# A change to a kernel

A Trainium2 kernel in raw Bass. Each change is traced through the code before it is run; then its result is given, and at the end why.

## The inputs

From the reference program:

~~~python
D_MODEL = 1024
BATCH = 1
SEQ = 512
DEPTH = 2
DEC_BATCH = 1
DEC_SEQ = 32
PAST_LEN = 1024
CHUNK = 64
HEAD_DIM = 64
A_HEADS = D_MODEL // 256
A_V_DIM = 2 * HEAD_DIM
A_WIDTH = A_HEADS * A_V_DIM
R_HEADS = D_MODEL // 256
R_KEY_DIM = HEAD_DIM
R_V_DIM = HEAD_DIM
R_WIDTH = R_HEADS * R_V_DIM
C_WIDTH = D_MODEL // 4
CONV_WIDTH = 31
MIX_WIDTH = A_WIDTH + R_WIDTH + C_WIDTH
_IN_COLS = [A_HEADS * 2 * HEAD_DIM, A_HEADS * 2 * HEAD_DIM, A_WIDTH,
            R_HEADS * R_KEY_DIM, R_HEADS * R_KEY_DIM, R_WIDTH, R_WIDTH, 2 * C_WIDTH]
IN_WIDTH = sum(_IN_COLS)
IN_SPLITS = [sum(_IN_COLS[:i + 1]) for i in range(len(_IN_COLS) - 1)]
N_BUCKETS = 32
MAX_DISTANCE = 128
Q_BLOCK = 128
ROPE_BASE = 10000.0
N_EXPERTS = 16
N_GROUPS = 4
EXPERTS_PER_GROUP = N_EXPERTS // N_GROUPS
TOP_K = 2
D_EXPERT = 512
PLE_DIM = 256
ALPHA = (2 * DEPTH) ** 0.25
BETA = (8 * DEPTH) ** -0.25
LN_EPS = 1e-5
NEG_INF = -1e30
kernel_name = "hybrid_streaming_encoder_step"
~~~

The reference program's inputs, by name, type and shape:

~~~text
x_prompt: float32 [1, 512, 1024]
x_sample: float32 [1, 32, 1024]
p_prompt: float32 [2, 1, 512, 256]
p_sample: float32 [2, 1, 32, 256]
cache_k: float32 [2, 1, 1024, 4, 128]
cache_v: float32 [2, 1, 1024, 4, 128]
state_ret: float32 [2, 1, 4, 64, 64]
state_conv: float32 [2, 1, 30, 256]
ln_emb_g: float32 [1024]
ln_emb_b: float32 [1024]
rel_bias: float32 [32, 4]
w_router: float32 [1024, 16]
b_router: float32 [16]
w_in: float32 [2, 1024, 3072]
lam_q1: float32 [2, 64]
lam_k1: float32 [2, 64]
lam_q2: float32 [2, 64]
lam_k2: float32 [2, 64]
subln_g: float32 [2, 128]
dw_w: float32 [2, 31, 256]
dw_b: float32 [2, 256]
conv_ln_g: float32 [2, 256]
conv_ln_b: float32 [2, 256]
w_out: float32 [2, 1024, 1024]
ln1_g: float32 [2, 1024]
ln1_b: float32 [2, 1024]
w_exp_gate: float32 [2, 16, 1024, 512]
w_exp_up: float32 [2, 16, 1024, 512]
w_exp_down: float32 [2, 16, 512, 1024]
ln2_g: float32 [2, 1024]
ln2_b: float32 [2, 1024]
w_ple_gate: float32 [2, 1024, 1024]
b_ple_gate: float32 [2, 1024]
w_ple_proj: float32 [2, 256, 1024]
~~~

## The kernel

This version passes the check below. Parts that the changes do not touch are left out, as marked.

~~~python
from contextlib import ExitStack
import numpy as np
import concourse.bass as bass
from concourse import mybir
F32 = mybir.dt.float32
I32 = mybir.dt.int32
BF16 = mybir.dt.bfloat16
ALU = mybir.AluOpType
ACT = mybir.ActivationFunctionType
X = mybir.AxisListType.X
P = 128
D = 1024
DEPTH = 2
SEQ, DEC = 512, 32
TOK = SEQ + DEC
TILES = 5
PAST = 1024
NKEY = PAST + DEC
H = 4
# ... lines 20 to 22 left out
CH = 256
# ... lines 24 to 26 left out
KC = D // P
# ... lines 28 to 37 left out
UOUT = UPAD - (CW - 1)
# ... lines 39 to 50 left out
ROWS = [P] * 4 + [DEC]
def span(t):
    return slice(t * P, t * P + ROWS[t])
# ... lines 54 to 56 left out
MIX_AT = {t: n for n, t in enumerate(MIX_ORDER)}
# ... lines 58 to 60 left out
def bank_plan():
    keys = []
    keys += [("x0", 0, 0), ("x0", 0, 1)]
    for t in range(TILES):
        keys += [("in", 2, t)] + [("x0", t + 1, a) for a in range(2) if t + 1 < TILES]
    keys += [("hw",)]
    for g in (5, 0, 1):
        keys += [("in", g, b, half) for b in FEATURE_BLOCKS[g] for half in range(2)]
    keys += [("ktok", t) for t in range(TILES)]
    keys += [("convT", t) for t in range(TILES)] + [("tail",)] + [None] * (TILES + 1)
# ... lines 71 to 84 stand in the diff
        return [("pp", t, 0), ("pp", t, 1)]
    late = [None] * 4
    late += [("wo", 0, 0), ("wo", 0, 1), ("wo", 1, 0), ("wo", 1, 1), ("wo", 4, 0), ("wo", 4, 1), ("logit",)]
    late += turn(0) + [("wo", 2, 0)] + turn(1) + [("wo", 2, 1)] + turn(4) + [("wo", 3, 0), ("wo", 3, 1)] + turn(2)
    late += [("pT", t) for t in range(TILES)] + project(0) + turn(3)
# ... lines 90 to 96 left out
    for key in keys + late:
        if key == ("logit",):
            held, b = True, LOGIT_BANK
        elif key in placed:
            b = placed[key]
        elif key in fixed:
# ... lines 103 to 120 left out
UNIT_AT = {u: (n % SLOTS, n // SLOTS) for n, u in enumerate(UNITS)}
SLOT_USES = len(UNITS) // SLOTS
assert len(UNITS) % SLOTS == 0
BLOCK_UNITS = [("gate", 0), ("gate", 1), ("up", 0), ("up", 1), ("down", 0), ("down", 1)]
BLOCK_SLOT = {u: (BEFORE_BLOCKS + n) % SLOTS for n, u in enumerate(BLOCK_UNITS)}
UNIT_ROOM = {u: n for n, u in enumerate(BLOCK_UNITS)}
ROOTS = ["conv"] + [("att", i) for i in range(4)] + ["ret", "ret_end", "samp"]
ROOTS += [("ln1", t) for t in MIX_ORDER] + [("ln2", t) for t in range(TILES)]
ROOT_AT = {k: n for n, k in enumerate(ROOTS)}
TURNS = [(rows, t) for rows in ("conv", "ret") for t in range(TILES)]
UNITS_ATT = [(i, h) for i in range(4) for h in range(H)]
def constants():
    c = {}
    c["ident"] = np.eye(P, dtype=np.float32)
    rel = np.arange(NREL) - REL0
    n = np.abs(rel)
    nf = np.maximum(n, 1).astype(np.float32)
    large = 8 + (np.log(nf / np.float32(8)) / np.float32(np.log(16.0)) * np.float32(8)).astype(np.int32)
# ... lines 139 to 173 left out
def encoder_step(nc, a, o, c):
    ctx = ExitStack()
    with ctx:
        def sb(name, shape, dt=F32):
            return ctx.enter_context(nc.sbuf_tensor(name, list(shape), dt))
        def sem(name):
            return ctx.enter_context(nc.semaphore(name))
        psum = ctx.enter_context(nc.psum_tensor("psum", [P, 8, 512], F32))
        bank = [psum[:, i, :] for i in range(8)]
        ring = sb("ring", [P, SLOTS, 4, 512])
        x = sb("x", [P, TILES, D])
        xT = sb("xT", [P, KC, TOK])
# ... lines 186 to 188 left out
        def part(at, *shape):
# ... lines 190 to 193 left out
            elif len(shape) == 3:
                ap = ap.rearrange("p (a b c) -> p a b c", a=shape[0], b=shape[1])
            return ap, at + n
        at = 0
        qT, at = part(at, H, TOK)
        mixT = [qT[:, kc, :] for kc in range(4)] + [xT[:, kc, :] for kc in range(4, KC)]
        kT, at = part(at, H, TOK)
        v_tok, at = part(at, TILES, 512)
        samp0 = at
        rqk, at = part(at, TILES, 512)
        rvg, at = part(at, TILES, 512)
        rqkT, at = part(at, 4, TOK)
        samp1 = at
        conv_at = at
        uT, at = part(at, 2, UPAD)
        cT, at = part(at, 2, UOUT)
        zero_at = at
        pbuf, at = part(at, 3, 2, 512)
        inner = region[:, at - 3072:at - 3072 + 2560].rearrange("p (t h i) -> p t h i", t=TILES, h=4)
        soft0 = at
        pT, at = part(at, 2, 512)
        o_tok, at = part(at, 2, 512)
# ... lines 216 to 218 left out
        c_tok, at = part(at, TILES, CH)
        assert at <= 23552, at
        at = samp0 + TILES * 512
        sp, at = part(at, 2, NKEY)
        spT, at = part(at, 9, P)
        so, at = part(at, 2, P)
        assert at <= samp1
        emb_lnp, _ = part(0, 2, D)
        sg, at = part(0, 512)
        hb, at = part(at, 512)
        hT, at = part(at, 4, P)
# ... lines 230 to 233 left out
        lnp, at = part(H * TOK, 2, D)
        assert at <= H * TOK + 2048
        yg, at = part(H * TOK + 2048, TILES, 2 * D)
        yg = yg.rearrange("p b (n d) -> p b n d", n=2)
        assert at == after_back
        wp, at = part(H * TOK + 8192, 2, D)
        prow, at = part(at, TILES, PLE)
        assert at <= after_back
        plp, at = part(after_back, TILES, D)
        lnp1, _ = part(after_back, 2, D)
        ye_at = at
        ye, at = part(at, D)
        pleT, _ = part(ye_at, 2, TOK)
        at = ye_at + 2 * TOK
        bple, _ = part(at, D)
        rt, at = part(at, 24, 80)
# ... lines 250 to 252 left out
        flat = xT[:].rearrange("p c t -> p (c t)")
# ... lines 254 to 262 left out
        at = 2 * D
        b_rows, at = part(at, 3, 512)
        boh, at = part(at, NREL)
        relb, at = part(at, H)
        assert at <= zero_at
        zero, _ = part(zero_at, D)
        ident = sb("ident", [P, P])
# ... lines 270 to 272 left out
        before = sb("before", [P, P], BF16)
# ... lines 274 to 359 left out
        rkd_done = sem("rkd_done")
# ... lines 361 to 365 left out
        cln_done = sem("conv_norm_done")
        conv_act = sem("conv_act")
# ... lines 368 to 370 left out
        g_used = {3: sem("rot_input_used"), 4: sem("ret_value_used")}
# ... lines 372 to 377 left out
        pT_done = sem("probT_done")
# ... lines 379 to 381 left out
        oT_done = sem("attnT_done")
        ck_full = [sem(f"cacheT_full{i}") for i in range(2)]
        ck_done = [sem(f"cacheT_done{i}") for i in range(2)]
        mt_full = sem("mix_turn_full")
        mt_done = sem("mix_turn_done")
# ... lines 387 to 442 left out
        def slot(u):
            s = UNIT_AT[u][0] if u in UNIT_AT else BLOCK_SLOT[u]
            return ring[:, s, :, :]
        def loads(l, u):
# ... lines 447 to 452 stand in the diff
            e = sp_
            def hold(signal, count):
                e.wait_ge(signal, count)
                e.sem_inc(sp_pass, 1)
            def embed(t):
                src = a["x_prompt"][0].rearrange("(t p) d -> p t d", p=P)[:, t, :] if t < 4 else a["x_sample"][0]
                e.dma_start(x[0:ROWS[t], t, :], src).then_inc(emb_in[t], 16)
# ... lines 460 to 472 left out
            def released(l, u):
# ... lines 474 to 481 left out
                elif u[1] in FEATURE_BLOCKS:
# ... lines 483 to 491 left out
            for l in range(DEPTH):
                L = bass.ds(l, 1)
                def unit(u):
# ... lines 495 to 497 left out
                    elif n < SLOTS:
                        ring_left(l)
                    elif n < BEFORE_BLOCKS:
                        hold(*released(l, UNITS[n - SLOTS]))
                    if u[0] == "in":
                        src = one(w_in[:, L, u[2], :, u[1], :])
                    elif u[0] == "wo":
                        src = one(w_out[:, L, u[2], :, u[1], :])
                    elif u[0] == "pg":
                        src = one(w_pg[:, L, u[2], :, u[1], :])
                    else:
                        src = one((ck if u[0] == "ck" else cv)[:, L, u[1], :, :])
                    e.dma_start(slot(u), src).then_inc(w_full[UNIT_AT[u][0]], 16)
                if l > 0:
                    hold(yg_full[TILES - 1], 32 * l)
                for n, u in enumerate(UNITS[:2]):
# ... lines 514 to 516 left out
                if l == 0:
# ... lines 518 to 523 left out
                    for dst, src in consts:
                        e.dma_start(dst, src).then_inc(consts_in, 16)
# ... lines 526 to 531 left out
                for n, name in enumerate(("lam_q1", "lam_k1", "lam_q2", "lam_k2")):
# ... lines 533 to 571 left out
                def weights(name, n, le):
                    src = {"gate": wg, "up": wu, "down": wd}[name]
                    return one(src[:, le, n, :, :])
# ... lines 575 to 669 left out
        def _(pl):
# ... lines 671 to 694 left out
            for l in range(DEPTH):
                root(root_no(l, "conv"), 5)
                for i in range(4):
                    root(root_no(l, ("att", i)), 4)
                root(root_no(l, "ret"), 12)
# ... lines 700 to 740 left out
        def rows_out(pe, l, i):
            pe.wait_ge(o_done, 4 * l + i + 1 + 1)
            for h in range(H):
                m = pe.transpose(bank[6 + i % 2][:, h * P:(h + 1) * P], o_tok[:, i % 2, h * P:(h + 1) * P], ident[:])
            m.then_inc(oT_full, 1)
        def sample_sum(pe, out, chunks, rows, weights, begun=False):
            pe.sem_inc(pe_pass, 1)
            for kc in chunks:
                for c in range(4):
                    m = pe.matmul(out[DEC * c:DEC * c + DEC, 0:P], rows(kc), weights(kc)[:, c * P:(c + 1) * P], start=kc == 0 and not begun, stop=kc == KC - 1)
            return m
        @block.tensor
        def _(pe):
# ... lines 754 to 756 left out
            def turned(l, key):
                pe.wait_ge(free[use(key)], taken(l, key) + 1 + 1)
            def turn_tile(l, name, ready, t):
                pe.wait_ge(ready, TILES * l + (MIX_AT[t] if name == "x1" else t) + 1)
                for s in range(2):
# ... lines 762 to 765 left out
                    for q in range(4):
                        m = pe.transpose(B(key)[:, q * ROWS[t]:(q + 1) * ROWS[t]],
                                         x[0:ROWS[t], t, (4 * s + q) * P:(4 * s + q + 1) * P],
                                         ident[0:ROWS[t], 0:ROWS[t]])
# ... lines 770 to 776 left out
            for l in range(DEPTH):
                if l == 0:
                    turn_tile(l, "x0", x_ready, 0)
                for t in range(TILES):
                    key = ("in", 2, t)
                    turned(l, ("x0", t, 0))
                    turned(l, ("x0", t, 1))
                    room(l, key)
                    if t == 4:
                        m = sample_sum(pe, B(key), range(KC), lambda kc: xT[:, kc, SEQ:TOK], lambda kc: slot(("in", 2, kc // 4))[:, kc % 4, :])
                        m.then_inc(full[use(key)], 1)
                        break
                    for kc in range(KC):
# ... lines 790 to 792 left out
                        m = pe.matmul(B(key)[0:ROWS[t], :], xT[:, kc, span(t)], slot(u)[:, kc % 4, :], start=kc == 0, stop=kc == KC - 1)
                        if kc == KC - 1:
                            m.then_inc(full[use(key)], 1)
                        elif kc == 5 and t + 1 < TILES:
# ... lines 797 to 805 left out
                for s in range(2):
                    m = pe.transpose(B(("hw",))[:, s * HD:(s + 1) * HD], hw[:, s * P:(s + 1) * P], ident[0:HD, 0:HD])
                m.then_inc(full[use(("hw",))], 1)
                for g in (5, 0, 1):
                    units = [("in", g, 0), ("in", g, 1)]
                    for n, b in enumerate(FEATURE_BLOCKS[g]):
                        for half in range(2):
                            room(l, ("in", g, b, half))
                        for kc in range(KC):
# ... lines 815 to 817 left out
                            for half in range(2):
                                key = ("in", g, b, half)
                                m = pe.matmul(B(key)[:, 0:HALF], w, xT[:, kc, half * HALF:(half + 1) * HALF], start=kc == 0, stop=kc == KC - 1)
                                if kc == KC - 1:
                                    m.then_inc(full[use(key)], 1)
                for half in range(2):
                    turned(l, ("in", 1, 3, half))
                for t in range(TILES):
                    key = ("ktok", t)
                    room(l, key)
                    for h in range(H):
                        m = pe.transpose(B(key)[0:ROWS[t], h * P:(h + 1) * P], kT[:, h, span(t)], ident[:])
                    m.then_inc(full[use(key)], 1)
                pe.wait_ge(conv_done, l + 1)
                for t in range(TILES):
# ... lines 833 to 835 left out
                    for s in range(2):
                        m = pe.transpose(B(key)[0:ROWS[t], s * P:(s + 1) * P], cT[:, s, c0:c0 + ROWS[t]], ident[:])
                    m.then_inc(full[use(key)], 1)
                room(l, ("tail",))
                for n, end in enumerate((CW - 1 + SEQ, UPAD)):
                    for s in range(2):
                        m = pe.transpose(B(("tail",))[0:CW - 1, (2 * n + s) * P:(2 * n + s + 1) * P], uT[:, s, end - (CW - 1):end], ident[:])
                m.then_inc(full[use(("tail",))], 1)
                n_att = len(UNITS_ATT)
                assert [use(("ktok", t)) for t in range(TILES)] == [7, 0, 1, 2, 3]
                for u in range(ATT_STEPS):
                    if u == 0:
                        for t in range(1, 4):
                            turned(l, ("ktok", t))
                    elif u == 1:
                        turned(l, ("ktok", 4))
                    elif u == 2:
                        for t in range(2, 4):
                            turned(l, ("convT", t))
                        turned(l, ("convT", 4))
                        turned(l, ("tail",))
                    if u < n_att:
                        i, h = UNITS_ATT[u]
                        if u >= 1:
                            pe.wait_ge(s_used, n_att * l + u)
                        nk = (i + 1) * P
                        for m2 in range(2):
                            r = slice(HD * m2, HD * m2 + HD)
                            m = pe.matmul(bank[m2][:, 0:nk], qT[r, h, span(i)], kT[r, h, 0:nk], start=True, stop=True)
                        m.then_inc(s_full, 1)
                    for g, t, half in pieces(u):
                        if t > 0 and half == 0:
                            pe.wait_ge(g_used[g], TILES * l + t)
# ... lines 869 to 871 left out
                        if (g, t) == (4, 4):
                            m = sample_sum(pe, bank[3], range(4 * half, 4 * half + 4), lambda kc: xT[:, kc, SEQ:TOK], lambda kc: slot(("in", 4, kc // 4))[:, kc % 4, :])
# ... lines 874 to 876 left out
                        for kc in range(4):
                            m = pe.matmul(bank[g - 1][0:ROWS[t], :], xT[:, 4 * half + kc, span(t)], slot(w)[:, kc, :],
# ... lines 879 to 881 left out
                    if 2 <= u < n_att + 2:
                        w = u - 2
                        i, h = UNITS_ATT[w]
                        pe.wait_ge(p_done, n_att * l + w + 1)
                        if w >= 2:
                            pe.wait_ge(pT_done, n_att * l + w - 1)
                        for j in range(i + 1):
                            m = pe.transpose(bank[4 + w % 2][:, j * P:(j + 1) * P], pbuf[:, w % 3, 0, j * P:(j + 1) * P], ident[:])
                        m.then_inc(pT_full, 1)
                    if u >= 3:
                        w = u - 3
                        i, h = UNITS_ATT[w]
                        pe.wait_ge(pT_done, n_att * l + w + 1)
                        if h == 0 and i > 1:
                            pe.wait_ge(oT_done, 4 * l + i - 1)
                        for j in range(i + 1):
                            m = pe.matmul(bank[6 + i % 2][:, h * VD:(h + 1) * VD], pT[:, w % 2, j * P:(j + 1) * P],
                                          v_tok[:, j, h * VD:(h + 1) * VD], start=j == 0, stop=j == i)
# ... lines 900 to 914 stand in the diff
                    for q in range(4):
                        m = pe.transpose(B(key)[:, q * ROWS[t]:(q + 1) * ROWS[t]], rqk[0:ROWS[t], t, q * P:(q + 1) * P],
                                         ident[0:ROWS[t], 0:ROWS[t]])
                    m.then_inc(full[use(key)], 1)
                def inside(t):
                    for b in range(2):
                        key = ("ri", t, b)
                        if b == 0 and use(key) != use(("rqkT", t)):
                            turned(l, ("rqkT", t))
                        room(l, key)
                    if t == 4:
                        pe.sem_inc(pe_pass, 1)
                    for q in range(2):
                        for b in range(2):
                            key = ("ri", t, b)
                            r = slice(HD * b, HD * b + HD)
                            m = pe.matmul(B(key)[0:ROWS[t], q * P:q * P + ROWS[t]], rqkT[r, 2 + q, span(t)], rqkT[r, q, span(t)],
                                          start=True, stop=True)
                            if q == 1:
                                m.then_inc(full[use(key)], 1)
                def turn_cache(h):
                    for n in range(2):
                        if h == 0:
                            u = ("ck", n)
                            turned(l, ("rqkT", 3 + n))
                            pe.wait_ge(w_full[UNIT_AT[u][0]], 16 * (loads(l, u) + 1))
                        elif h == 2:
                            pe.wait_ge(mt_done, len(TURNS) * l + TILES)
                        else:
                            pe.wait_ge(ck_done[n], H * l + h)
                        for q in range(4):
# ... lines 946 to 965 stand in the diff
                        for h in range(H):
                            at = P * (t % 4) + HD * (h // 2)
# ... lines 968 to 981 stand in the diff
                    state = t if t < 4 else 5
                    for b in range(2):
                        room(l, ("rc", t, b))
                    if t == 4:
                        pe.sem_inc(pe_pass, 1)
                    for q in range(2):
                        for b in range(2):
                            key = ("rc", t, b)
                            r = slice(HD * b, HD * b + HD)
                            m = pe.matmul(B(key)[0:ROWS[t], q * HD:(q + 1) * HD], rqkT[r, q, span(t)], rst[r, state, q, :], start=True, stop=True)
                            if q == 1:
                                m.then_inc(full[use(key)], 1)
                                last_on[use(key)] = key
                    key = ("ro", t)
                    last_on[use(key)] = key
                    room(l, key)
                    pe.wait_ge(inner_done, TILES * l + t + 1)
                    if t == 4:
                        pe.sem_inc(pe_pass, 1)
                    for h in range(H):
# ... lines 1002 to 1019 stand in the diff
                            m = pe.matmul(bank[4 + 3 * m2][DEC * h:DEC * h + DEC, 0:DEC], qT[r, h, SEQ:TOK], kT[r, h, SEQ:TOK], start=True, stop=True)
                        m.then_inc(ss_full, 1)
                sample_scores((0, 1))
                turn_cache(2)
                turn_cache(3)
                sample_scores((2, 3))
                pe.wait_ge(ret_done, l + 1)
# ... lines 1027 to 1032 stand in the diff
                        turned(l, ("x1", t, s))
                    key, r, n = ("logit",), ROWS[t], MIX_AT[t]
                    if n == 0:
                        room(l, key)
                    else:
                        pe.wait_ge(lp_done, TILES * l + n)
                    pe.sem_inc(pe_pass, 1)
                    for j in range(2):
                        for g in range(4):
                            m = pe.matmul(B(key)[32 * g:32 * g + 32, P:P + r], w_rt[:, 2 * g + j, :], xT[:, 2 * g + j, span(t)], start=j == 0, stop=j == 1)
# ... lines 1043 to 1050 left out
                def product(t, n):
                    key = ("wo", t, n)
                    room(l, key)
                    if t == 4:
                        m = sample_sum(pe, B(key), range(KC), lambda kc: mixT[kc][:, SEQ:TOK], lambda kc: slot(("wo", n, kc // 4))[:, kc % 4, :])
                        m.then_inc(full[use(key)], 1)
                        return
                    for kc in range(KC):
                        u = ("wo", n, kc // 4)
                        if t == 0 and kc % 4 == 0:
                            pe.wait_ge(w_full[UNIT_AT[u][0]], 16 * (loads(l, u) + 1))
# ... lines 1062 to 1069 stand in the diff
                    m = pe.transpose(bank[kb // 4][0:w, (kb % 4) * P:(kb % 4 + 1) * P], sp[:, 0, kb * P:kb * P + w], ident[:])
                    if kb in (3, 7, 8):
                        m.then_inc(sT_full, 1)
                product(0, 1)
                pe.wait_ge(sT_done, 3 * (l + 1))
# ... lines 1075 to 1089 left out
                product(1, 0)
                pe.wait_ge(so_done, l + 1)
                pe.transpose(bank[4][:, 0:P], so[:, 0, :], ident[:]).then_inc(soT_full, 1)
                pe.wait_ge(soT_done, l + 1)
                product(1, 1)
                def turn_prow(t):
# ... lines 1096 to 1099 left out
                    for s in range(2):
                        m = pe.transpose(B(key)[:, s * ROWS[t]:(s + 1) * ROWS[t]], prow[0:ROWS[t], t, s * P:(s + 1) * P], ident[0:ROWS[t], 0:ROWS[t]])
                    m.then_inc(full[use(key)], 1)
                def project(t):
                    turned(l, ("pT", t))
                    for n in range(2):
                        key = ("pp", t, n)
                        room(l, key)
                        for s in range(2):
                            m = pe.matmul(B(key)[0:ROWS[t], :], pleT[:, s, span(t)], wp[:, s, n * 512:(n + 1) * 512], start=s == 0, stop=s == 1)
                        m.then_inc(full[use(key)], 1)
                product(4, 0)
                product(4, 1)
                turn_tile(l, "x1", x1_ready, 0)
                product(2, 0)
                part_sums(0)
                turn_tile(l, "x1", x1_ready, 1)
                product(2, 1)
# ... lines 1118 to 1120 left out
                product(3, 0)
                logits(1)
                part_sums(4)
                product(3, 1)
# ... lines 1125 to 1155 left out
                turned(l, ("rank",))
                turned(l, ("seat",))
                turned(l, ("pp", 4, 1))
# ... lines 1159 to 1163 left out
                def turn_rows(k):
                    pe.wait_ge(xe_full, 16 * (base + k + 1))
                    for q in range(KC):
                        m = pe.transpose(bank[q // 4][:, (q % 4) * P:(q % 4 + 1) * P], xe[:, q::KC], ident[:])
# ... lines 1168 to 1192 left out
                def turn_hidden(k):
                    pe.wait_ge(h_done, base + k + 1 + 1)
                    for q in range(4):
                        m = pe.transpose(bank[4 + 3 * (q // 2)][:, (q % 2) * P:(q % 2 + 1) * P], hb[:, q::4], ident[:])
# ... lines 1197 to 1209 left out
                def turn_last():
                    pe.wait_ge(last_built, l + 1)
                    pe.sem_inc(pe_pass, 1)
                    for t in range(TILES):
                        out = bank[4][:, t * P:(t + 1) * P] if t < 4 else bank[7][:, 0:DEC]
                        m = pe.transpose(out, last_rows[t][0:ROWS[t], :], ident[0:ROWS[t], 0:ROWS[t]])
                    m.then_inc(last_turned, 1)
                def from_last(t):
                    for n in range(2):
                        key = ("last", t, n)
                        room(l, key)
                        pe.matmul(B(key)[0:ROWS[t], :], last_T[:, span(t)], ye[:, n * 512:(n + 1) * 512], start=True, stop=True).then_inc(full[use(key)], 1)
# ... lines 1222 to 1238 left out
                for t in range(TILES):
                    turned(l, ("x2", t, 0))
                    turned(l, ("x2", t, 1))
                    for n in range(2):
                        key = ("pg", t, n)
                        room(l, key)
                        if t == 4:
# ... lines 1246 to 1251 left out
                            m = sample_sum(pe, B(key), range(KC), lambda kc: xT[:, kc, SEQ:TOK], lambda kc: slot(("pg", n, kc // 4))[:, kc % 4, :], begun=True)
                            m.then_inc(full[use(key)], 1)
                            continue
                        for kc in range(KC):
# ... lines 1256 to 1258 left out
                            m = pe.matmul(B(key)[0:ROWS[t], :], xT[:, kc, span(t)], slot(u)[:, kc % 4, :], start=kc == 0, stop=kc == KC - 1)
# ... lines 1260 to 1266 left out
        def values(sc, l, i):
# ... lines 1268 to 1275 left out
            sc.activation(o_tok[:, i % 2, :], bank[6 + i % 2][:, :], ACT.Copy).then_inc(sq_done, 1)
        def quarters(sc, dst, src, func=ACT.Copy):
            for c in range(4):
                m = sc.activation(dst[:, c * P:(c + 1) * P], src[DEC * c:DEC * c + DEC, 0:P], func)
# ... lines 1280 to 1285 left out
        def _(sc):
            def filled(l, key):
                sc.wait_ge(full[use(key)], taken(l, key) + 1)
            def take(l, key, dst, src, func=ACT.Copy):
                filled(l, key)
                sc.activation(dst, src, func).then_inc(free[use(key)], 1)
            def quad(ap, r):
                return ap[:, 0:4 * r].rearrange("p (q r) -> p q r", q=4)
            sc.dma_start(ident[:], c["ident"]).then_inc(ident_bias, 16)
            for dst, src in ((boh[0:32], c["bucket"]), (relb[0:32], a["rel_bias"])):
                sc.dma_start(dst, src).then_inc(biasc_in, 16)
            for signal in (*free, out_k, out_c, o_done, silu_done, h_done, ye_done, y_out, gate_full, up_full, gate_read, up_read, *dn_full, xe_low_turned, xe_turned):
                sc.sem_inc(signal, 1)
            for l in range(DEPTH):
                def x0_turned(l, t):
                    for s in range(2):
                        key = ("x0", t, s)
                        take(l, key, xT[:, 4 * s:4 * s + 4, span(t)], quad(B(key), ROWS[t]))
# ... lines 1304 to 1310 left out
                for t in range(TILES):
                    if t > 0 or l == 0:
                        x0_turned(l, t)
                    if l == 0 and t == 1:
                        for n in range(3):
                            w = min(512, NREL - 512 * n)
                            sc.wait_ge(ident_bias, 16 + n + 1)
                            sc.activation(b_rows[0:H, n, 0:w], bank[BIAS_BANK[n]][0:H, 0:w], ACT.Copy).then_inc(bias_row, 1)
# ... lines 1319 to 1337 left out
                for t in range(TILES):
                    key = ("convT", t)
                    filled(l, key)
                    sc.activation(c_tok[0:ROWS[t], t, :], B(key)[0:ROWS[t], 0:CH], ACT.Copy).then_inc(free[use(key)], 1)
                    sc.drain()
                    sc.sem_inc(c_copied, 1)
                n_att = len(UNITS_ATT)
                def rows_in(i):
                    sc.wait_ge(oT_full, 4 * l + i + 1)
                    sc.activation(qT[:, :, span(i)], quad(bank[6 + i % 2], P), ACT.Copy).then_inc(oT_done, 1)
                for u in range(ATT_STEPS):
                    if u < n_att:
                        nk = (UNITS_ATT[u][0] + 1) * P
                        sc.wait_ge(s_max, n_att * l + u + 1)
                        for m2 in range(2):
                            m = sc.activation(pbuf[:, u % 3, m2, 0:nk], pbuf[:, u % 3, m2, 0:nk], ACT.Exp,
                                              bias=nmax[:, u % 3, m2:m2 + 1], accum_out=psm[:, u % 3, m2:m2 + 1])
                        m.then_inc(p_exp, 1)
                    for g, t, half in pieces(u):
# ... lines 1357 to 1361 left out
                        if t == 4:
                            quarters(sc, rvg[0:DEC, 4, :], bank[3]).then_inc(g_used[4], 1)
                        else:
                            sc.activation(rvg[:, t, :], bank[3][:, :], ACT.Copy).then_inc(g_used[4], 1)
                    if 2 <= u < n_att + 2:
                        w = u - 2
                        nk = (UNITS_ATT[w][0] + 1) * P
                        sc.wait_ge(pT_full, n_att * l + w + 1)
                        sc.activation(pT[:, w % 2, 0:nk], bank[4 + w % 2][:, 0:nk], ACT.Copy).then_inc(pT_done, 1)
                    if u >= 7 and (u - 7) % 4 == 0:
                        values(sc, l, (u - 7) // 4)
                    if u >= 10 and (u - 10) % 4 == 0:
                        rows_in((u - 10) // 4)
                values(sc, l, 3)
                for t in range(TILES):
# ... lines 1377 to 1399 stand in the diff
                for n in range(TILES, 2 * TILES):
                    turned_in(n, *TURNS[n])
                sc.wait_ge(ss_max, l + 1)
                for m2 in range(2):
                    m = sc.activation(sp[:, m2, :], sp[:, m2, :], ACT.Exp, bias=nmax[:, 0, m2:m2 + 1], accum_out=psm[:, 0, m2:m2 + 1])
                m.then_inc(ss_exp, 1)
                sc.wait_ge(sT_full, 3 * l + 1)
                sc.activation(spT[:, 0:4, :], quad(bank[0], P), ACT.Copy).then_inc(sT_done, 1)
                sc.wait_ge(sT_full, 3 * l + 3)
                sc.activation(spT[0:DEC, 8, :], bank[2][0:DEC, 0:P], ACT.Copy).then_inc(sT_done, 1)
                sc.wait_ge(soT_full, l + 1)
                sc.activation(qT[:, :, SEQ:TOK], quad(bank[4], DEC), ACT.Copy).then_inc(soT_done, 1)
# ... lines 1412 to 1417 left out
                def x1_turned(t):
                    for s in range(2):
                        key = ("x1", t, s)
                        take(l, key, xT[:, 4 * s:4 * s + 4, span(t)], quad(B(key), ROWS[t]))
# ... lines 1422 to 1428 left out
                def parts_copied(t):
                    n = MIX_AT[t]
                    sc.wait_ge(lp_full, TILES * l + n + 1)
                    sc.activation(part_logits[:, n % 2, 0:ROWS[t]], bank[LOGIT_BANK][:, P:P + ROWS[t]], ACT.Copy).then_inc(lp_done, 1)
                for n, t in enumerate(MIX_ORDER[:-1]):
# ... lines 1434 to 1436 left out
                for t in range(TILES):
                    key = ("pT", t)
                    r = ROWS[t]
                    take(l, key, pleT[:, :, span(t)], B(key)[:, 0:2 * r].rearrange("p (s r) -> p s r", s=2))
# ... lines 1441 to 1452 left out
                def rows_half(k):
                    sc.wait_ge(xe_low_turned, base + k + 1 + 1)
                    sc.activation(xeT[:, 0:4, :], quad(bank[0], P), ACT.Copy).then_inc(xeT_low, 1)
                def silu(k):
                    sc.wait_ge(gate_full, base + k + 1 + 1)
                    sc.wait_ge(h_done, base + k + 1)
                    sc.activation(sg, bank[2][:, :], ACT.Silu).then_inc(silu_done, 1)
                def hidden_half(k):
                    sc.wait_ge(hT_full, base + k + 1)
                    sc.activation(hT[:, 0:2, :], bank[4][:, 0:2 * P].rearrange("p (q r) -> p q r", q=2), ACT.Copy).then_inc(hT_done, 1)
                def result(k):
                    sc.wait_ge(dn_full[0], base + k + 1 + 1)
                    sc.wait_ge(y_out, 16 * (base + k) + 1)
                    sc.activation(ye[:, 0:512], bank[5][:, :], ACT.Copy).then_inc(ye_done, 1)
# ... lines 1467 to 1472 left out
                sc.activation(last_T[:, 0:SEQ], bank[4][:, :], ACT.Copy).then_inc(last_home, 1)
                sc.activation(last_T[:, SEQ:TOK], bank[7][:, 0:DEC], ACT.Copy).then_inc(last_home, 1)
# ... lines 1475 to 1481 left out
                for n in range(2):
                    sc.activation(lnp[:, n, :], lnp_near[:, n, :], ACT.Copy).then_inc(ln2p_home, 1)
# ... lines 1484 to 1487 left out
                sc.activation(ye[:, 512:1024], bank[6][:, :], ACT.Copy).then_inc(ye_done, 1)
                for t in range(TILES):
                    for s in range(2):
                        key = ("x2", t, s)
                        take(l, key, xT[:, 4 * s:4 * s + 4, span(t)], quad(B(key), ROWS[t]))
# ... lines 1493 to 1504 left out
        def _(ve):
# ... lines 1506 to 1510 left out
            def root_of(number, src, cols, scale=None, after=None):
# ... lines 1512 to 1514 left out
                if scale is None:
                    ve.tensor_scalar(rq[:, 0:cols], src, EPS, None, ALU.add).then_inc(root_ask, 1)
                else:
                    ve.tensor_scalar(rq[:, 0:cols], src, scale, EPS, ALU.mult, ALU.add).then_inc(root_ask, 1)
# ... lines 1519 to 1556 left out
            for l in range(DEPTH):
                n_att = len(UNITS_ATT)
# ... lines 1559 to 1579 left out
                def convolve(n):
                    for _ in range(min(n, len(taps))):
# ... lines 1582 to 1584 left out
                        src = uT[:, s, j:j + UOUT]
                        if j == 0:
                            m = ve.tensor_scalar(cT[:, s, :], src, hwT[:, s, 32:33], hwT[:, s, HD - 1:HD], ALU.mult, ALU.add)
                        else:
                            m = ve.scalar_tensor_tensor(cT[:, s, :], src, hwT[:, s, 32 + j:33 + j], cT[:, s, :], ALU.mult, ALU.add)
# ... lines 1590 to 1616 left out
                def rotate(t):
# ... lines 1618 to 1620 left out
                    ov = rqk[0:r, t, :].rearrange("p (h s d) -> p h s d", h=8, s=2)
# ... lines 1622 to 1628 left out
                    ve.tensor_tensor(tb, pv[:, :, 1, :], cos, ALU.mult).then_inc(g_used[3], 1)
# ... lines 1630 to 1634 left out
                    m = ve.tensor_tensor(rkd[0:r, t, :].rearrange("p (h d) -> p h d", h=H),
                                         rqk[0:r, t, CH:512].rearrange("p (h d) -> p h d", h=H), kd, ALU.mult)
                    if t == TILES - 1:
                        m.then_inc(rkd_done, 1)
                def conv_norm(step):
                    if step == 2:
                        root_of(root_no(l, "conv"), mv[:, :, 1], TILES)
                        ve.tensor_copy(crr[:], rr[:, 0:TILES])
                    for t in range(TILES):
# ... lines 1644 to 1649 left out
                        else:
                            ve.scalar_tensor_tensor(c_tok[0:r, t, :], c_tok[0:r, t, :], crr[0:r, t:t + 1], clnp[0:r, 1, :], ALU.mult, ALU.add).then_inc(cln_done, 1)
# ... lines 1652 to 1655 left out
                def combine(w):
                    nk = (UNITS_ATT[w][0] + 1) * P
                    ve.wait_ge(p_exp, n_att * l + w + 1)
# ... lines 1659 to 1671 left out
                for u in range(n_att + 1):
                    if u < n_att:
                        i, h = UNITS_ATT[u]
                        nk = (i + 1) * P
                        ve.wait_ge(s_full, n_att * l + u + 1)
# ... lines 1677 to 1702 left out
                for t in range(4):
                    for q in range(2):
                        at = P * t + HD * q
                        m = ve.scalar_tensor_tensor(rst[:, t + 1, q, :], rst[:, t, q, :], rdec[:, 3, q:q + 1], B(("kv", 0))[:, at:at + HD], ALU.mult, ALU.add)
                    if t == 3:
                        m.then_inc(free[use(("kv", 0))], 1)
# ... lines 1709 to 1711 left out
                    m = ve.scalar_tensor_tensor(rst[:, 6, q, :], rst[:, 5, q, :], rdec[:, 3, 2 + q:3 + q], B(("kv", 1))[:, HD * q:HD * q + HD], ALU.mult, ALU.add)
                m.then_inc(free[use(("kv", 1))], 1)
# ... lines 1714 to 1718 left out
                for t in range(TILES):
# ... lines 1720 to 1729 left out
                    ve.tensor_tensor(rqk[0:r, t, 0:CH], rqk[0:r, t, 0:CH], B(key)[0:r, 0:CH], ALU.add).then_inc(free[use(key)], 1)
# ... lines 1731 to 1739 left out
                for t in range(TILES):
                    r = ROWS[t]
                    oh = rqk[0:r, t, 0:CH].rearrange("p (h d) -> p h d", h=H)
                    if t in (0, 3):
                        ve.wait_ge(root_got, root_no(l, "ret" if t == 0 else "ret_end") + 1)
# ... lines 1745 to 1803 left out
                def rows(i, n):
# ... lines 1805 to 1881 left out
                tiles = rt[0:1, 18, 63:64]
# ... lines 1883 to 2038 left out
~~~

## The check

Each version is built for the chip and then run in the instruction-level simulator with its race detector on. The run must end, and the outputs must be finite and agree with the reference within bounds. A version can fail by a data race, a semaphore race, a deadlock, NaN or inf, wrong values, a read of memory that it has not written, or a refusal by the build. The simulator fills memory that was never written with NaN and refuses most reads of bytes that still belong to an earlier tile.

## Change 1, to the kernel above

~~~diff
--- before.py
+++ after.py
@@ -71,14 +71,12 @@
     fixed = {("convT", t): (4, 5, 6, 7, 4)[t] for t in range(TILES)}
     fixed["tail",] = 5
     keys += [("rqkT", t) for t in range(TILES)]
-    keys += [("kv", 0), ("kv", 1)]
-    placed = {}
+    placed = {("kv", 0): 0, ("kv", 1): 7}
     for n, b in enumerate((1, 2, 3, 4, 1, 2, 3, 4, 7, 0)):
         placed["ri", n // 2, n % 2] = b
-    for n in range(3 * TILES):
-        kind = [("rc", n // 3, 0), ("rc", n // 3, 1), ("ro", n // 3)][n % 3]
-        placed[kind] = (1, 2, 3, 4, 7, 0)[n % 6]
-    keys += list(placed)
+    for t, banks in enumerate(((1, 2, 3), (4, 7, 0), (1, 2, 3), (0, 1, 2), (4, 7, 3))):
+        placed["rc", t, 0], placed["rc", t, 1], placed["ro", t] = banks
+    keys += [None] * 2 + list(placed)
     def turn(t):
         return [("x1", t, 0), ("x1", t, 1)]
     def project(t):
@@ -447,6 +445,10 @@
             return l * SLOT_USES + UNIT_AT[u][1]
         def root_no(l, key):
             return TILES + l * len(ROOTS) + ROOT_AT[key]
+        def turn_room(n):
+            if n < TILES:
+                return 5 + n % 2, 0
+            return ((5, 0), (5, 2 * P), (6, 0), (6, 2 * P), (6, 0))[n - TILES]
         block = ctx.enter_context(nc.Block())
         @block.sync
         def _(sp_):
@@ -900,15 +902,16 @@
                         m.then_inc(pv_full, 1)
                     if u >= 7 and (u - 7) % 4 == 2:
                         rows_out(pe, l, (u - 9) // 4)
-                pe.wait_ge(pT_done, n_att * (l + 1))
-                for g in g_used:
-                    pe.wait_ge(g_used[g], TILES * (l + 1))
                 assert [use(("rqkT", t)) for t in range(TILES)] == [2, 3, 4, 5, 6]
                 for t in range(TILES):
                     key = ("rqkT", t)
                     assert use(key) != 7
                     pe.wait_ge(rot_done, TILES * l + t + 1)
                     room(l, key)
+                    if t < 2:
+                        pe.wait_ge(g_used[3 + t], TILES * (l + 1))
+                    elif t < 4:
+                        pe.wait_ge(pT_done, n_att * (l + 1) + t - 3)
                     if t == 4:
                         pe.wait_ge(oT_done, 4 * l + 3)
                         pe.sem_inc(pe_pass, 1)
@@ -946,20 +949,14 @@
                             m = pe.transpose(bank[5 + n][:, q * P:(q + 1) * P], slot(("ck", n))[:, q, h * P:(h + 1) * P], ident[:])
                         m.then_inc(ck_full[n], 1)
                 def turn_rows_of(src, t, n):
-                    if n >= 2 and n != TILES and n != TILES + 1:
-                        pe.wait_ge(mt_done, len(TURNS) * l + n - 1)
+                    b, at = turn_room(n)
                     if t == 4:
                         pe.sem_inc(pe_pass, 1)
                     for s in range(2):
-                        m = pe.transpose(bank[5 + n % 2][:, s * ROWS[t]:(s + 1) * ROWS[t]], src[0:ROWS[t], t, s * P:(s + 1) * P], ident[0:ROWS[t], 0:ROWS[t]])
+                        m = pe.transpose(bank[b][:, at + s * ROWS[t]:at + (s + 1) * ROWS[t]], src[0:ROWS[t], t, s * P:(s + 1) * P], ident[0:ROWS[t], 0:ROWS[t]])
                     m.then_inc(mt_full, 1)
                 assert use(("rqkT", 3)) == 5 and use(("rqkT", 4)) == 6
-                for t in range(2):
-                    inside(t)
-                rows_out(pe, l, 3)
-                pe.wait_ge(oT_done, 4 * (l + 1))
-                pe.wait_ge(rkd_done, l + 1)
-                for n, tiles in ((0, range(4)), (1, [4])):
+                def states(n, tiles):
                     key = ("kv", n)
                     room(l, key)
                     for t in tiles:
@@ -968,14 +965,18 @@
                             m = pe.matmul(B(key)[HD * (h % 2):HD * (h % 2) + HD, at:at + HD], rkd[0:ROWS[t], t, HD * h:HD * h + HD],
                                           rvg[0:ROWS[t], t, HD * h:HD * h + HD], start=True, stop=True)
                     m.then_inc(full[use(key)], 1)
+                pe.wait_ge(rkd_done, l + 1)
+                states(0, range(4))
+                inside(0)
+                inside(1)
+                rows_out(pe, l, 3)
+                turn_cache(0)
                 inside(2)
-                turn_cache(0)
+                pe.wait_ge(oT_done, 4 * (l + 1))
+                states(1, [4])
                 inside(3)
+                turn_cache(1)
                 inside(4)
-                turn_cache(1)
-                pe.wait_ge(conv_act, TILES * (l + 1))
-                for n in range(2):
-                    pe.wait_ge(ck_done[n], H * l + 2)
                 pe.wait_ge(r_done, l + 1)
                 last_on = {}
                 for t in range(TILES):
@@ -1002,18 +1003,27 @@
                         m = pe.matmul(B(key)[0:ROWS[t], HD * h:HD * h + HD], inner[0:ROWS[t], t, (h % 2) * 2 + h // 2, 0:ROWS[t]],
                                       rvg[0:ROWS[t], t, HD * h:HD * h + HD], start=True, stop=True)
                     m.then_inc(full[use(key)], 1)
+                    pe.wait_ge(conv_act, TILES * l + t + 1)
+                    if t < 2:
+                        pe.wait_ge(ck_done[t], H * l + 2)
+                    else:
+                        pe.wait_ge(mt_done, len(TURNS) * l + t - 1)
                     turn_rows_of(c_tok, t, t)
-                for b in (1, 2, 3, 4, 7, 0):
-                    turned(l, last_on[b])
                 def sample_scores(pair):
                     for n in range(2):
                         for h in pair:
                             pe.wait_ge(ck_done[n], H * l + h + 1)
+                        if pair[0] == 0:
+                            for m2 in range(2):
+                                turned(l, last_on[2 * m2 + n])
                         pe.sem_inc(pe_pass, 1)
                         for m2 in range(2):
                             r = slice(HD * m2, HD * m2 + HD)
                             for h in pair:
                                 pe.matmul(bank[2 * m2 + n][DEC * h:DEC * h + DEC, :], qT[r, h, SEQ:TOK], kcT[r, h % 2, n * 512:(n + 1) * 512], start=True, stop=True)
+                    if pair[0] == 0:
+                        for b in (4, 7):
+                            turned(l, last_on[b])
                     for h in pair:
                         for m2 in range(2):
                             r = slice(HD * m2, HD * m2 + HD)
@@ -1027,6 +1037,8 @@
                 for n in range(2):
                     pe.wait_ge(ck_done[n], H * (l + 1))
                 for t in range(TILES):
+                    if t == 4:
+                        pe.wait_ge(mt_done, len(TURNS) * l + TILES + 3)
                     turn_rows_of(rqk, t, TILES + t)
                 def part_sums(t):
                     for s in range(2):
@@ -1062,8 +1074,9 @@
                         m = pe.matmul(B(key)[0:ROWS[t], :], mixT[kc][:, span(t)], slot(u)[:, kc % 4, :], start=kc == 0, stop=kc == KC - 1)
                     m.then_inc(full[use(key)], 1)
                 assert [use(("wo", t, n)) for t, n in ((0, 0), (0, 1), (1, 0))] == [5, 6, 7]
+                pe.wait_ge(mt_done, len(TURNS) * l + TILES + 2)
+                product(0, 0)
                 pe.wait_ge(mt_done, len(TURNS) * (l + 1))
-                product(0, 0)
                 pe.wait_ge(ss_done, l + 1)
                 for kb in range(9):
                     w = P if kb < 8 else DEC
@@ -1377,23 +1390,25 @@
                     key = ("rqkT", t)
                     take(l, key, rqkT[:, :, span(t)], quad(B(key), ROWS[t]))
                 rows_in(3)
-                for t in range(TILES):
-                    sc.wait_ge(cln_done, TILES * l + t + 1)
-                    m = sc.activation(c_tok[0:ROWS[t], t, :], c_tok[0:ROWS[t], t, :], ACT.Silu)
-                    m.then_inc(conv_act, 1)
                 def cache_in(h):
                     for n in range(2):
                         sc.wait_ge(ck_full[n], H * l + h + 1)
                         sc.activation(kcT[:, h % 2, n * 512:(n + 1) * 512], bank[5 + n][:, :], ACT.Copy).then_inc(ck_done[n], 1)
+                cache_in(0)
+                for t in range(TILES):
+                    sc.wait_ge(cln_done, TILES * l + t + 1)
+                    m = sc.activation(c_tok[0:ROWS[t], t, :], c_tok[0:ROWS[t], t, :], ACT.Silu)
+                    m.then_inc(conv_act, 1)
+                cache_in(1)
                 def turned_in(n, rows, t):
                     r, f = ROWS[t], 4 if rows == "ret" else 6
+                    b, at = turn_room(n)
                     sc.wait_ge(mt_full, len(TURNS) * l + n + 1)
-                    sc.activation(xT[:, f:f + 2, span(t)], bank[5 + n % 2][:, 0:2 * r].rearrange("p (s r) -> p s r", s=2), ACT.Copy).then_inc(mt_done, 1)
-                cache_in(0)
+                    sc.activation(xT[:, f:f + 2, span(t)], bank[b][:, at:at + 2 * r].rearrange("p (s r) -> p s r", s=2), ACT.Copy).then_inc(mt_done, 1)
+                turned_in(0, *TURNS[0])
                 sc.activation(rvg[:, 0:4, CH:512], rvg[:, 0:4, CH:512], ACT.Silu)
                 sc.activation(rvg[0:DEC, 4, CH:512], rvg[0:DEC, 4, CH:512], ACT.Silu).then_inc(rg_done, 1)
-                cache_in(1)
-                for n in range(TILES):
+                for n in range(1, TILES):
                     turned_in(n, *TURNS[n])
                 cache_in(2)
                 cache_in(3)
~~~

### Trace

1. The hunks.
- `bank_plan`: `("kv",0)` placed in bank 0, `("kv",1)` in bank 7; new rc/ro bank table; two `None` keys.
- `turn_room(n)`: conv turns keep bank 5+n%2, column 0; ret turns n=5..9 go to (5,0), (5,256), (6,0), (6,256), (6,0).
- rqkT loop on PE: global `pT_done` and `g_used` waits become per-tile waits.
- `turn_rows_of` loses its `mt_done` wait; `states` becomes a function; PE order of `states`, `inside`, `rows_out`, `turn_cache` changes.
- rc/ro loop: `conv_act`, `ck_done`, `mt_done` waits per tile; `turned(last_on)` moves into `sample_scores`.
- Ret turns: one `mt_done` wait at t==4.
- `product(0,0)` waits `mt_done` 7 instead of 10.
- ScalarE: order of `cache_in`, Silu, `turned_in`; `turned_in` reads `turn_room`.

2. Bank plan. The asserted rqkT banks 2..6 put the next round-robin uses at 7 and 0, so the two kv keys swap. The two `None` keys keep the position count. The assigning loop is mostly left out. The `free` chain follows `placed` order. Bank 0: kv0, ri(4,1), ro1, rc(3,0). Bank 7: kv1, ri(4,0), rc(1,1), rc(4,1). PE issues `states(0)`, `states(1)`, `inside(4)`, then the rc loop, the same order. `last_on` gets 0: rc(3,0), 1: rc(3,1), 2: ro3, 3: ro4, 4: rc(4,0), 7: rc(4,1); the lookups 0,2,1,3,4,7 all exist.

3. rqkT waits, l=0, n_att=16. t=0 writes bank 2 after `g_used[3]>=5`, t=1 bank 3 after `g_used[4]>=5`, matching `bank[g - 1]`. t=2 writes bank 4, last read by the pT copy of w=14, the 15th increment; the wait is 16-1=15. t=3 writes bank 5, w=15, wait 16. t=4 writes bank 6, last read by `rows_in(2)`, `oT_done>=3`. Each bank's last reader is awaited.

4. `states(0)` into bank 0. The last attention reader of bank 0 handles scores u=15. PE waited `p_done>=16` at u=17, and `combine` waits `p_exp`, which follows `s_max`. `rvg` is complete by `g_used[4]>=5`, `rkd` by `rkd_done`. `inside(0)` writes banks 1, 2 behind the same chain and `turned(rqkT,0)`.

5. Bank 7. `rows_out(3)` waits `o_done`, writes bank 7; `rows_in(3)` reads it; `states(1)` follows `oT_done>=4`. On ScalarE `rows_in(3)` stands before `cache_in(0)`, and PE issues `rows_out(3)` before `turn_cache(0)`, so those orders agree. `turn_cache(0)` waits `turned(rqkT,3+n)` for banks 5, 6; `turn_cache(1)` waits `ck_done[n]>=1`.

6. Deadlock through the Silu loop? ScalarE now needs `cln_done` before `cache_in(1)`. It needed `cln_done` before `cache_in(0)` earlier, so the dependency only moved later. PE's `inside(4)` does not need `cache_in(1)`. `rg_done` now follows `turned_in(0)`, which needs PE's t=0 trip: `r_done`, `inner_done>=1`, `conv_act>=1`, `ck_done[0]>=2`. The VectorE wait on `rg_done` is left out. No printed line forms a cycle.

7. Conv turns. n=0 bank 5 after `ck_done[0]>=2`; n=1 bank 6 after `ck_done[1]>=2`; n=2 bank 5 after `mt_done>=1` (turn 0 read); n=3 bank 6 after 2; n=4 bank 5 after 3. `turn_cache(2)` waits `mt_done>=5`. Banks 5 and 6 alternate cleanly here.

8. Sample scores. n=0 writes banks 0, 2 and n=1 banks 1, 3, each after `turned(last_on[...])`; banks 4, 7 likewise. Do they read `qT[..., SEQ:TOK]` or `kcT` too early? `ck_done[n]>=h+1` is unchanged. `turn_cache(2)` leads to an overwrite of `kcT[:,0]`; its `ck_full` increment follows the score matmuls on PE, and the Trainium skill, "TensorE: Matmul & The Clock Gate", states matmuls complete in program order.

9. Ret turns, l=0. After `ret_done>=1` and `ck_done[n]>=4`, PE runs:
- n=5: bank 5 columns 0:256, `mt_full`=6.
- n=6: bank 5 columns 256:512, no wait, `mt_full`=7.
- n=7: bank 6 columns 0:256, no wait, 8.
- n=8: bank 6 columns 256:512, no wait, 9.
- n=9: waits `mt_done>=8`, bank 6 columns 0:64, 10.
ScalarE `turned_in(5)` waits `mt_full>=6` and reads bank 5 columns 0:256 on all 128 partitions. What orders that read against the n=6 transposes into bank 5? PE has no wait between n=5 and n=6, and ScalarE waits only for 6, not 7. Nothing does. The bytes are disjoint, but the Trainium skill, "PSUM — Partial Sum Buffer", states that a TensorE write and a ScalarE read on one bank and quadrant collide even at disjoint columns, and that guarding goes by bank, not address. The same gap stands between `turned_in(7)` and n=8, and between `turned_in(8)` (bank 6, 256:512) and n=9, which waits only for turn 7. Byte overwrites are covered: n=9 reuses turn 7's columns after `mt_done>=8`.

10. Does the passing code contradict that rule? `parts_copied` reads `bank[LOGIT_BANK][:, P:P+r]` while logits share that bank, but the waits of `logits` are left out, so that case settles nothing. The printed old code kept turns on alternating banks with `mt_done>=n-1`, that is, guarded by bank.

11. `product(0,0)` into bank 5 after `mt_done>=7`: turns 5 and 6, the readers of bank 5, are done. It reads `xT[:,4:6,span(0)]` from turn 5, `xT[:,6:8,span(0)]` from turn 0, and `qT[:,:,span(0)]` from `rows_in(0)`. All are written by then. `product(0,1)` into bank 6 follows `mt_done>=10`. For l=1 every count shifts by 10, and the pattern repeats.

12. ScalarE neighbours. The Silu on `rvg[..., CH:512]` writes columns that PE's `ro` and kv matmuls (columns 0:256) do not read. Its earlier write is ordered through `g_used[4]`, then PE, then `mt_full`. `cache_in(0)` now precedes the `cln_done` waits; the placement of `kcT` is left out, but PE's `turn_cache(0)` follows `p_done>=16` and `pT_done>=16`. `turn_cache(0)` no longer follows `oT_done>=4`, which concerns bank 7 and `qT` only. New operand shapes are legal: `at+2r` is at most 512.

13. Weighing. Counts, data readiness and overwrites close in steps 3 to 8 and 11. The one unordered pair in printed lines is the bank sharing of step 9, missing on every schedule and first met at n=5/6 in layer 0. A cycle through `rg_done` rests on unseen lines and is not counted. The doubt is whether the detector judges by bank or by bytes; by the skill's rule it is a conflict. The forecast is a PSUM bank conflict on bank 5, between the ScalarE copy of turn 5 and the PE transposes of turn 6.

Verdict before the run: it fails with a data race (chance of passing: 27 in 100).

### Result

The version failed with a data race.

~~~text
PsumBankConflict: PSUM bank conflict (core 0): Activation READ(psum) and the earlier PE WRITE(psum) both use PSUM bank 5, partitions 0-31, and nothing orders them: the earlier instruction is PE instruction #737 and engine Activation is only synchronized with PE instructions through #735.
Prior Instruction I-3518 :  PE Matmult out=[dt.float32@psum_set+2944:[[4096, 128], [1, 128]]] in=[dt.float32@ident_set:[[128, 128], [1, 128]], dt.float32@region_set+7552:[[23552, 128], [1, 128]]] start_tensor_calc=True stop_tensor_calc=True is_transpose=True tile_size=(128, 128) tile_position=(0, 0)  update:S[mix_turn_full]++1
Current Instruction I-6683 : ACT Activation wait:S[mix_turn_full]>=6 out=[dt.float32@xT_set+2176:[[4352, 128], [544, 2], [1, 128]]] in=[dt.float32@psum_set+2560:[[4096, 128], [1, 256]], 0, 1, 0] func=ActivationFunctionType.Copy  update:S[mix_turn_done]++1
~~~

## Trying a fix

Step 9 found it: the Activation wait `mix_turn_full>=6` reads bank 5 from psum+2560, while PE #737, turn 6's transpose at psum+2944, is unordered. A repair orders whole banks, so turns 7, 8 and 9 in bank 6 need it too; packing stays.

~~~diff
--- before.py
+++ after.py
@@ -1039,5 +1039,5 @@
                 for t in range(TILES):
                     if t == 4:
-                        pe.wait_ge(mt_done, len(TURNS) * l + TILES + 3)
+                        pe.wait_ge(mt_done, len(TURNS) * l + TILES + 4)
                     turn_rows_of(rqk, t, TILES + t)
                 def part_sums(t):
@@ -1404,5 +1404,6 @@
                     r, f = ROWS[t], 4 if rows == "ret" else 6
                     b, at = turn_room(n)
-                    sc.wait_ge(mt_full, len(TURNS) * l + n + 1)
+                    shared = 1 if n in (TILES, TILES + 2) else 0
+                    sc.wait_ge(mt_full, len(TURNS) * l + n + 1 + shared)
                     sc.activation(xT[:, f:f + 2, span(t)], bank[b][:, at:at + 2 * r].rearrange("p (s r) -> p s r", s=2), ACT.Copy).then_inc(mt_done, 1)
                 turned_in(0, *TURNS[0])
~~~

In layer 0 the copies of turns 5 and 7 now wait for counts 7 and 9, so both writes of the bank precede its first read. Turn 9 waits `mt_done>=9`, past both reads of bank 6. PE issues turns 5 to 8 without waiting for these copies, so no cycle arises. The wait of 7 before `product(0, 0)` still covers bank 5. What remains is a later fault that the stop hid, perhaps in sample scores or layer 1; that is the smaller risk. Chance of passing: 85 in 100.

The patched version passed the check.

The pass, in the simulator and through both layers, bears out the cause; the patched version was not run on a chip. It cures the fault and keeps the half-bank packing. The bank 6 pairs were mended in the same run, so no run tested them alone. Turn 9's transposes can no longer overlap turn 8's copy, an overlap that was itself one of the conflicts. The later wait for 7 before `product(0, 0)` is redundant behind the new wait for 9, as it already was behind the wait for 8.

## Why change 1 failed

By the Trainium skill, "PSUM — Partial Sum Buffer", two engines must be ordered per bank and quadrant, even on disjoint columns. By that page a chip raises a collision error and the reader mostly gets wrong data when the accesses overlap in time. In the starting kernel `bank[5 + n % 2]` alternated; turns 5 and 6 followed the `ck_done` waits, and n≥7 waited for `mt_done` to count the previous copy in its bank.

The trace in hindsight. The forecast was right, by the real cause. Step 9 decided it. Step 13 is false in "The one unordered pair": step 9 lists three (5/6, 7/8, 8/9), all ordered in the patched version. The run settles step 13's doubt: the detector judges by bank and quadrant, not by bytes. The patched version keeps the reorderings of steps 2 to 8 and 12 and ran to its end, so the `rg_done` cycle of step 6 did not occur in the simulator. Steps 2, 4 (the `s_max` chain), 6, 10 and 12 (`kcT` placement) rested on left-out lines.

To carry over. When a change packs separately signalled results into different columns of one PSUM bank, check that any two accesses by different engines to one bank and quadrant are ordered by a chain of waits, whichever comes first and whatever columns they touch.
